# A change to a kernel

A Trainium2 kernel in Tile for eight cores. Each change is traced through the code before it is run; then its result is given, and at the end why.

## The inputs

From the reference program:

~~~python
D_MODEL = 1024
BATCH = 1
SEQ = 512
DEPTH = 2
N_MEM = 256
HEAD_DIM = 64
ROPE_DIM = HEAD_DIM // 4
ROPE_THETA = 500000.0
RMS_EPS = 1e-6
N_TOK_HEADS = 12
N_MEM_HEADS = 4
MIX_WIDTH = (N_TOK_HEADS + N_MEM_HEADS) * HEAD_DIM
MEM_Q = N_MEM_HEADS * HEAD_DIM
D_FF = ((8 * D_MODEL // 3 + 255) // 256) * 256
Q_BLOCK = 128
DSA_KV_RANK = 128
DSA_NOPE = HEAD_DIM - ROPE_DIM
IDX_HEADS = 8
IDX_DIM = 64
DSA_TOPK_MAX = 256
DSA_COLS = [N_TOK_HEADS * HEAD_DIM, DSA_KV_RANK, ROPE_DIM,
            IDX_HEADS * IDX_DIM, IDX_DIM, IDX_HEADS, MEM_Q]
NSA_GROUPS = 2
NSA_HPG = N_TOK_HEADS // NSA_GROUPS
CMP_LEN = 32
CMP_STRIDE = 16
CMP_HIDDEN = 128
SLC_LEN = 64
SLC_TOP_MAX = 16
WIN = 512
NSA_Q_BLOCK = 64
FORCE_SCORE = 1e9
NSA_KV = NSA_GROUPS * HEAD_DIM
NSA_COLS = [N_TOK_HEADS * HEAD_DIM, NSA_KV, NSA_KV, NSA_KV, NSA_KV, NSA_KV, NSA_KV,
            N_TOK_HEADS * 3, MEM_Q]
N_A = (DEPTH + 1) // 2
N_B = DEPTH // 2
kernel_name = "hybrid_dsa_nsa_memory_trunk"
def setup_float32(seed: int = 0) -> dict:
    key = jax.random.key(0)
    ks = jax.random.split(key, 24)
    def w(k, shape, fan_in):
        return jax.random.normal(k, shape, jnp.float32) * fan_in ** -0.5
    def gain(k, shape):
        return 1.0 + 0.02 * jax.random.normal(k, shape, jnp.float32)
    return {
        "x": jax.random.normal(ks[0], (BATCH, SEQ, D_MODEL), jnp.float32),
        "mem": jax.random.normal(ks[1], (BATCH, N_MEM, D_MODEL), jnp.float32),
        "attn_norm": gain(ks[2], (DEPTH, D_MODEL)),
        "mem_norm": gain(ks[3], (DEPTH, D_MODEL)),
        "ffn_norm": gain(ks[4], (DEPTH, D_MODEL)),
        "final_norm": gain(ks[5], (D_MODEL,)),
        "dsa_w_in": w(ks[6], (N_A, D_MODEL, sum(DSA_COLS)), D_MODEL),
        "dsa_ckv_norm": gain(ks[7], (N_A, DSA_KV_RANK)),
        "dsa_w_uk": w(ks[8], (N_A, DSA_KV_RANK, DSA_NOPE), DSA_KV_RANK),
        "dsa_w_uv": w(ks[9], (N_A, DSA_KV_RANK, HEAD_DIM), DSA_KV_RANK),
        "nsa_w_in": w(ks[10], (N_B, D_MODEL, sum(NSA_COLS)), D_MODEL),
        "nsa_cmp_pos_k": 0.1 * jax.random.normal(ks[11], (N_B, CMP_LEN, HEAD_DIM), jnp.float32),
        "nsa_cmp_pos_v": 0.1 * jax.random.normal(ks[12], (N_B, CMP_LEN, HEAD_DIM), jnp.float32),
        "nsa_cmp_k_w1": w(ks[13], (N_B, CMP_LEN * HEAD_DIM, CMP_HIDDEN), CMP_LEN * HEAD_DIM),
        "nsa_cmp_k_w2": w(ks[14], (N_B, CMP_HIDDEN, HEAD_DIM), CMP_HIDDEN),
        "nsa_cmp_v_w1": w(ks[15], (N_B, CMP_LEN * HEAD_DIM, CMP_HIDDEN), CMP_LEN * HEAD_DIM),
        "nsa_cmp_v_w2": w(ks[16], (N_B, CMP_HIDDEN, HEAD_DIM), CMP_HIDDEN),
        "mem_w_kv": w(ks[17], (DEPTH, D_MODEL, 2 * MEM_Q), D_MODEL),
        "w_o": w(ks[18], (DEPTH, MIX_WIDTH, D_MODEL), MIX_WIDTH),
        "ffn_w_in": w(ks[19], (DEPTH, D_MODEL, 2 * D_FF), D_MODEL),
        "ffn_w_down": w(ks[20], (DEPTH, D_FF, D_MODEL), D_FF),
    }
def setup_float32(seed=0):
    import zlib
    import numpy as np
    out = dict(_drawn_inputs(seed))
    spreads = {}
    factors = {'attn_norm': 2.761,
     'mem_norm': 8.0,
     'ffn_norm': 2.759,
     'final_norm': 7.303,
     'dsa_ckv_norm': 8.0,
     'nsa_cmp_pos_k': 8.0,
     'nsa_cmp_pos_v': 8.0}
    for name, (base, spread) in spreads.items():
        noise = np.random.default_rng([zlib.crc32(name.encode()), seed]).standard_normal(out[name].shape)
        drawn = base * np.exp(spread * noise) if base else spread * noise
        out[name] = __import__('jax').numpy.asarray(drawn.astype(out[name].dtype))
    for name, factor in factors.items():
        out[name] = (out[name] * factor).astype(out[name].dtype)
    return out
def setup_inputs():
    return {k: jnp.asarray(v).astype(jnp.bfloat16) for k, v in setup_float32(0).items()}
~~~

## The kernel

This version passes the check below. Parts that the changes do not touch are left out, as marked.

~~~python
import math
import numpy as np
import ml_dtypes
from concourse import mybir
import concourse.bass as bass
from concourse.kernels.custom_comms.mesh import tile_mesh_allgather_device, tile_mesh_alltoall_device
F32 = mybir.dt.float32
BF = mybir.dt.bfloat16
H16 = mybir.dt.float16
ACT = mybir.ActivationFunctionType
ALU = mybir.AluOpType
AX = mybir.AxisListType
# ... lines 13 to 50 left out
def kernel(tc, ins, outs):
    nc = tc.nc
    V, S, P, T, Y = nc.vector, nc.scalar, nc.gpsimd, nc.tensor, nc.sync
# ... lines 54 to 58 left out
    d_jm = nc.inline_tensor((np.arange(96)[:, None] % 6 == np.arange(6)[None, :]).astype(np.float32), name="jm")
    d_rot = nc.inline_tensor(n_rot, name="rot")
    d_idf = nc.inline_tensor(eye, name="idf")
    rows = np.arange(768)
# ... lines 63 to 68 left out
    with tc.sbuf_pool(name="sb", bufs=1) as sb, tc.sbuf_pool(name="rot", bufs=2) as rot, tc.sbuf_pool(name="rot3", bufs=3) as rot3, \
# ... lines 70 to 75 left out
        def px(shape, dt=F32):
            return ps1.tile(shape, dt, name="x", tag="x")
        def pt(shape, dt=F32):
            return ptile("t", shape, dt)
        def pS(shape=(128, 512)):
            return ps4.tile(list(shape), F32, name="S", tag="S")
        def sbt(name, shape, dt=F32, tag=None):
            return sb.tile(shape, dt, name=name, tag=tag or name)
        warm = sbt("warm", [1, 2])
        V.memset(warm[:], 0.0)
        S.activation(out=warm[:], in_=warm[:], func=ACT.Exp)
# ... lines 87 to 93 left out
        S.dma_start(out=idf[:], in_=d_idf[:])
        load_x(Y, 0)
        S.dma_start(out=gall[0:16, :], in_=ins["attn_norm"].rearrange("a (k p) -> (a k) p", p=128))
# ... lines 97 to 102 left out
        S.dma_start(out=tab2[:], in_=d_tab[bass.ds(pid, 1)].rearrange("o u c -> (o u) c"))
# ... lines 104 to 123 left out
        ent = sbt("ent", [128, 384], BF)
# ... lines 125 to 127 left out
        jm = sbt("jm", [96, 6])
        Y.dma_start(out=jm[:], in_=d_jm[:])
        rotm = sbt("rotm", [128, 128], H16)
        Y.dma_start(out=rotm[:], in_=d_rot[:])
        idb = sbt("idb", [128, 128], BF)
        V.tensor_copy(out=idb[:], in_=idf[:])
        idh = sbt("idh", [128, 128], H16)
        V.tensor_copy(out=idh[:], in_=idf[:])
# ... lines 136 to 142 left out
        V.tensor_tensor(out=istk[:], in0=idf[:, 0:64], in1=idf[:, 64:128], op=ALU.add)
# ... lines 144 to 166 left out
        V.tensor_copy(out=gT[:, 0:16], in_=gps[:])
# ... lines 168 to 170 left out
        V.tensor_tensor(out=xgf[:], in0=xps[:], in1=gbc(0, 64), op=ALU.mult)
        xhl = sbt("xhl", [128, 8, 128], BF)
        S.copy(out=xhl[:, :, 0:64], in_=xgf[:])
        V.tensor_tensor(out=xhl[:, :, 64:128], in0=xgf[:], in1=xhl[:, :, 0:64], op=ALU.subtract)
        ss0 = sbt("ss0", [64, 1])
        junk = sbt("junk", [128, 1024], BF)
        S.activation(out=junk[0:64, :], in_=xt[:], func=ACT.Square, accum_out=ss0[:])
        V.tensor_scalar(out=ss0[:], in0=ss0[:], scalar1=1.0 / 1024, scalar2=EPS, op0=ALU.mult, op1=ALU.add)
# ... lines 179 to 181 left out
        V.tensor_scalar(out=rs8[:], in0=rs0[0:64, :], scalar1=0.125, scalar2=None, op0=ALU.mult)
        xT = sbt("xT0", [128, 8, 64], F32, "xr0")
        S.copy(out=xT[:], in_=xps[:])
        x16 = sbt("x16", [128, 8, 64], H16)
        V.tensor_copy(out=x16[:], in_=xgf[:])
# ... lines 187 to 191 left out
        for k in range(8):
            T.matmul(p1[:, 144:216], lhsT=xhl[:, k, :], rhs=w0[:, k, 1424:1496], start=k == 0, stop=k == 7)
        for k in range(8):
            T.matmul(p1[:, 0:144], lhsT=xhl[:, k, :], rhs=w0[:, k, 768:912], start=k == 0, stop=k == 7)
        c1 = sbt("c1", [64, 216])
        comb(c1[:], p1[:], 216, "c1t")
        V.tensor_scalar(out=c1[:], in0=c1[:], scalar1=rs0[:], scalar2=None, op0=ALU.mult)
        rope(V, c1[:, 144:208].unsqueeze(1), c1[:, 144:208].unsqueeze(1), 1, "rki")
        ks = sbt("ks", [64, 2, 2, 64], H16)
        kin_ = c1[:, 144:208].unsqueeze(1).to_broadcast([64, 2, 64])
        S.copy(out=ks[:, 0], in_=kin_)
        V.tensor_tensor(out=ks[:, 1], in0=kin_, in1=ks[:, 0], op=ALU.subtract)
        kps = pt([128, 2, 64], H16)
# ... lines 205 to 207 left out
        V.tensor_copy(out=kiT[:], in_=kps[:].rearrange("p a t -> p (a t)"))
        kiAll = sbt("kiAll", [128, 8, 128], H16)
        tile_mesh_allgather_device(tc, kiAll[:], kiT[:], "R p f -> S p R f", replica_groups=GROUPS)
        gps2 = pt([128, 56], BF)
        T.transpose(gps2[:], gall[:], idb[0:56, 0:56])
        S.copy(out=gT[:, 16:56], in_=gps2[:, 16:56])
        ssm = sbt("ssm", [128, 2])
        for a in range(2):
            S.activation(out=junk[:], in_=memt[:, a, :], func=ACT.Square, accum_out=ssm[:, a:a + 1])
        rsm = sbt("rsm", [128, 2])
        P.tensor_scalar(out=rsm[:], in0=ssm[:], scalar1=1.0 / 1024, scalar2=EPS, op0=ALU.mult, op1=ALU.add)
        rsqrt(rsm[:], rsm[:], 2)
        Dm = sbt("Dm", [128, 2, 128], H16)
        for a in range(2):
            S.activation(out=Dm[:, a, :], in_=idf[:], func=ACT.Copy, scale=rsm[:, a:a + 1])
        memT = sbt("memT", [128, 8, 256], H16, "hA0")
        for kk in range(4):
# ... lines 225 to 228 left out
            S.copy(out=memT[:, 2 * kk:2 * kk + 2, :], in_=mp[:])
# ... lines 230 to 233 left out
        V.tensor_scalar(out=sg[:], in0=c1[:, 208:216], scalar1=0.0, scalar2=2.0, op0=ALU.is_ge, op1=ALU.mult)
        V.tensor_scalar(out=sg[:], in0=sg[:], scalar1=-1.0, scalar2=None, op0=ALU.add)
        wabs = sbt("wabs", [64, 8])
        V.scalar_tensor_tensor(out=wabs[:], in0=c1[:, 208:216], scalar=8 ** -0.5 * 64 ** -0.5, in1=sg[:], op0=ALU.mult, op1=ALU.mult)
        V.tensor_scalar(out=wabs[:], in0=wabs[:], scalar1=rs0[:], scalar2=None, op0=ALU.mult)
        p2 = px([128, 512])
        for k in range(8):
            T.matmul(p2[:], lhsT=xhl[:, k, :], rhs=w0[:, k, 912:1424], start=k == 0, stop=k == 7)
# ... lines 242 to 244 left out
        V.tensor_tensor(out=qi[:], in0=qi[:], in1=wabs[:].unsqueeze(2).to_broadcast([64, 8, 64]), op=ALU.mult)
        qs = sbt("qs", [64, 8, 2, 64], H16)
        S.copy(out=qs[:, :, 0, :], in_=qi[:])
        V.tensor_tensor(out=qs[:, :, 1, :], in0=qi[:], in1=qs[:, :, 0, :], op=ALU.subtract)
        qps = pt([128, 8, 64], H16)
# ... lines 250 to 252 left out
        S.copy(out=qiT[:], in_=qps[:].rearrange("p h d -> p (h d)"))
        wps = pt([128, 8])
# ... lines 255 to 260 left out
        V.tensor_tensor(out=Wd[:], in0=istk[:].unsqueeze(1).to_broadcast([128, 4, 64]), in1=wsel[:].unsqueeze(2).to_broadcast([128, 4, 64]), op=ALU.mult)
        ss2 = sbt("ss2", [64, 1])
        S.activation(out=junk[0:64, 0:128], in_=c1[:, 0:128], func=ACT.Square, accum_out=ss2[:])
        rs2 = sbt("rs2", [64, 1])
        V.tensor_scalar(out=rs2[:], in0=ss2[:], scalar1=1.0 / 128, scalar2=EPS, op0=ALU.mult, op1=ALU.add)
        rsqrt(rs2[:], rs2[:], 1)
        ckn = sbt("ckn", [64, 128], H16)
        V.scalar_tensor_tensor(out=ckn[:], in0=c1[:, 0:128], scalar=rs2[:], in1=gck[:], op0=ALU.mult, op1=ALU.mult)
        cps = pt([128, 64], H16)
        T.transpose(cps[:], ckn[:], idh[0:64, 0:64])
        ckT = sbt("ckT", [128, 64], H16)
        S.copy(out=ckT[:], in_=cps[:])
# ... lines 273 to 275 left out
        V.tensor_copy(out=kv16[:, 16:128], in_=kvp[:])
        rope(V, kv16[:, 0:64].unsqueeze(1), c1[:, 128:144].unsqueeze(1), 1, "rkr")
        kvt = pt([128, 64], H16)
        T.transpose(kvt[:], kv16[:], idh[0:64, 0:64])
        pay = sbt("pay", [128, 64], H16)
        S.copy(out=pay[:], in_=kvt[:])
        kvAll = sbt("kvAll", [128, 8, 64], H16)
        tile_mesh_allgather_device(tc, kvAll[:], pay[:], "R p f -> S p R f", replica_groups=GROUPS)
        mq = px([128, 256])
# ... lines 285 to 287 left out
        S.copy(out=kvm[:], in_=mq[:])
# ... lines 289 to 291 left out
        V.tensor_scalar(out=cb[:], in0=posr2[0:64, 0:512], scalar1=tab[:, 32:33], scalar2=NEG, op0=ALU.is_gt, op1=ALU.mult)
        cb2 = sbt("cb2", [128, 256])
        V.tensor_scalar(out=cb2[:], in0=posr2[:, 0:256], scalar1=tab2[:, 33:34], scalar2=NEG, op0=ALU.is_gt, op1=ALU.mult)
# ... lines 295 to 297 left out
        for hp in range(4):
            lp = pS()[:]
            T.matmul(lp, lhsT=qiT[:, 128 * hp:128 * hp + 128], rhs=kin1, start=True, stop=False)
            T.matmul(lp, lhsT=qiT[:, 128 * hp:128 * hp + 128], rhs=kin2, start=False, stop=True)
            r = rot3.tile([128, 2, 512], H16, name="R%d" % hp, tag="npT" if hp % 2 else "npp")
            S.activation(out=r[:, 0], in_=lp, func=ACT.Relu)
            V.scalar_tensor_tensor(out=r[:, 1], in0=lp, scalar=0.0, in1=r[:, 0], op0=ALU.max, op1=ALU.subtract)
            R.append(r)
        hps = [po([128, 256]), px([128, 256])]
        for half in range(2):
            b = 64 * half
            for hp in range(4):
                for a in range(2):
                    T.matmul(hps[half][b:b + 64, :], lhsT=Wd[:, hp, :], rhs=R[hp][:, a, 256 * half:256 * half + 256], start=hp + a == 0, stop=hp + a == 4)
        sc2 = sbt("sc2", [128, 256])
        for half in range(2):
            b = 64 * half
            V.tensor_tensor(out=sc2[b:b + 64, :], in0=hps[half][b:b + 64, :], in1=cb2[b:b + 64, :], op=ALU.add)
        sps = pt([64, 512])
        for hp in range(4):
            for a in range(2):
                T.matmul(sps[:], lhsT=Wd[:, hp, :], rhs=R[hp][:, a], start=hp + a == 0, stop=hp + a == 4)
        sp1 = sbt("sp1", [64, 512], F32, "xgf")
        S.copy(out=sp1[:], in_=sps[:])
        sc = cb
        P.tensor_tensor(out=sc[:], in0=sp1[:], in1=cb[:], op=ALU.add)
# ... lines 324 to 336 left out
        S.activation(out=q16[:, 0:512], in_=p3[0][0:64, :], func=ACT.Identity, scale=rs8[:])
        S.activation(out=q16[:, 512:1024], in_=p3[1][0:64, :], func=ACT.Identity, scale=rs8[:])
        qh = q16[:, 0:768].rearrange("p (h d) -> p h d", d=64)
        rope(P, qh, qh, 12, "rq")
        qtp = pt([64, 12, 64], H16)
# ... lines 342 to 344 left out
        S.copy(out=qT[:], in_=qtp[:].rearrange("d h t -> d t h"))
        qTf = qT[:].rearrange("d t h -> d (t h)")
        def mem_values(l):
            vm = sbt("vm%d" % l, [128, 2, 4, 64], H16)
            vp = pt([128, 2, 4, 64], H16)
# ... lines 350 to 352 left out
            S.copy(out=vm[:], in_=vp[:])
# ... lines 354 to 357 left out
        def u_reduce(u):
            n, nk, nr = u["n"], u["nk"], u["rows"]
            u["mn"] = rot3.tile([128, 2], F32, name="amn")
            V.tensor_reduce(out=u["mn"][0:nr, 0:n], in_=u["sp"][0:nr, 0:n * nk].rearrange("p (m k) -> p m k", m=n), axis=AX.X, op=ALU.max, negate=True)
        def u_exp(u):
            n, nk, nr = u["n"], u["nk"], u["rows"]
            u["pp"] = rot3.tile([128, 512], H16, name="npp", tag="npp")
            u["ls"] = rot3.tile([128, 2], F32, name="als")
            for m in range(n):
                S.activation(out=u["pp"][0:nr, nk * m:nk * m + nk], in_=u["sp"][0:nr, nk * m:nk * m + nk], func=ACT.Exp, bias=u["mn"][0:nr, m:m + 1], accum_out=u["ls"][0:nr, m:m + 1])
        def u_diag(u):
            n, nr = u["n"], u["rows"]
# ... lines 370 to 372 left out
            for m in range(n):
                D = u["D"][0:nr, m, 0:nr]
                if u.get("shadow"):
                    S.activation(out=D, in_=idh[0:nr, 0:nr], func=ACT.Copy, scale=rl[0:nr, m:m + 1])
                elif u["gate"]:
                    P.tensor_scalar(out=D, in0=idh[0:nr, 0:nr], scalar1=rl[0:nr, m:m + 1], scalar2=u["gate"][m], op0=ALU.mult, op1=ALU.mult)
                else:
                    V.tensor_scalar(out=D, in0=idh[0:nr, 0:nr], scalar1=rl[0:nr, m:m + 1], scalar2=None, op0=ALU.mult)
        def u_T(u):
            n, nk, nr = u["n"], u["nk"], u["rows"]
            u["tp"] = pt([128, 4, 128])
            for b in range(n * nk // 128):
                T.matmul(u["tp"][:, b, 0:nr], lhsT=u["pp"][0:nr, 128 * b:128 * b + 128], rhs=u["D"][0:nr, 128 * b // nk, 0:nr], start=True, stop=True)
        def u_copy(u, eng):
# ... lines 387 to 393 stand in the diff
            for i in range(min(3, n)):
# ... lines 395 to 413 stand in the diff
                if k >= 2:
                    units[k - 2]["pv"](units[k - 2]["pT"])
                for f in extras.get(k, ()):
                    f()
            for k in (n - 2, n - 1):
                units[k]["pv"](units[k]["pT"])
        def mem_units(l, qm, oT, vm):
            b0 = 64 * l
            mo = []
            def unit(pr):
# ... lines 424 to 426 left out
                def pv(pT):
                    if pr == 0:
                        mo.append(po([128, 2, 128]))
                    for c in range(2):
                        T.matmul(mo[0][:, pr, :], lhsT=vm[:, c, 2 * pr:2 * pr + 2, :].rearrange("p a d -> p (a d)"), rhs=pT[:, c, :], start=c == 0, stop=c == 1)
                    if pr == 1:
                        for half in range(2):
                            b = 64 * half
                            S.copy(out=oT[b:b + 64, 6:8, :], in_=mo[0][b:b + 64, :, b:b + 64])
                return {"n": 1, "nk": 256, "rows": 128, "scores": scores, "pv": pv, "gate": None}
            return [unit(0), unit(1)]
        oT0 = sbt("oT0", [128, 8, 64], H16)
        vm0 = mem_values(0)
        mqt = pt([64, 4, 64], H16)
# ... lines 441 to 443 left out
        S.copy(out=qm0[:], in_=mqt[:])
        vm1 = mem_values(1)
        def gate(dst, src):
            P.tensor_copy(out=dst, in_=src)
# ... lines 448 to 450 left out
        def load_wo(l, after):
# ... lines 452 to 454 left out
            wo.append(w)
        def load_ffn(l, after):
# ... lines 457 to 468 left out
            wg.append(g)
            wd.append(d)
# ... lines 471 to 479 left out
        for kv, nm in enumerate(("k", "v")):
            Y.dma_start(out=w2[:, kv, :], in_=ins["nsa_cmp_%s_w2" % nm][0])
            Y.dma_start(out=pe[:, kv, :], in_=ins["nsa_cmp_pos_%s" % nm][0])
        def load_w1(after):
            for kv in range(2):
                gate(w1[0:1, kv, 0, 0:1], after)
            for kv, nm in enumerate(("k", "v")):
                Y.dma_start(out=w1[:, kv], in_=ins["nsa_cmp_%s_w1" % nm][0].rearrange("(q p) h -> p q h", p=128))
# ... lines 488 to 492 left out
        HS = (slice(0, 32), slice(32, 64))
        def rstd(sq, n, nm, pp=px):
            sp = pp([64, 1])
            for k in range(8):
                T.matmul(sp[0:n, :], lhsT=sq[:, k, :], rhs=onesb[:], start=k == 0, stop=k == 7)
            rs = sbt(nm + "rs", [64, 1])
            V.tensor_scalar(out=rs[0:n, :], in0=sp[0:n, :], scalar1=1.0 / 1024, scalar2=EPS, op0=ALU.mult, op1=ALU.add)
            rsqrt(rs[0:n, :], rs[0:n, :], 1)
            return rs
        def gained(out, xT, gi):
            V.tensor_tensor(out=out, in0=xT, in1=gbc(gi, 32), op=ALU.mult)
        def warmup(src, rhs, n):
            wp = pt([64, 512])
# ... lines 506 to 516 stand in the diff
            xa = sbt(nm + "xa", [128, 8, 32], F32, "xa%d" % h)
            V.tensor_tensor(out=xa[:], in0=xin, in1=pp[:], op=ALU.add)
            n = 256 + 64 * h
            hT = rsn[l] if h else sbt(nm + "h", [128, n], BF, "fh0")
            gained(hT[:, 0:256].rearrange("p (k t) -> p k t", t=32), xa[:], 4 + l)
            hA = sbt("hA%d%d" % (l, h), [128, 8, n], BF, "hA%d" % h)
            tile_mesh_allgather_device(tc, hA[:], hT[:], "R p f -> S p R f", replica_groups=GROUPS)
            sq = sbt(nm + "sq", [128, 8, 32], BF, "nsq%d" % h)
            S.activation(out=sq[:], in_=xa[:], func=ACT.Square)
            pq = pt
            dg = sbt(nm + "dg", [32, 32], F32, "fdg%d" % h)
            def scales():
                r1 = rstd(sq, 32, nm, pq)
                V.tensor_scalar(out=dg[:], in0=idf[0:32, 0:32], scalar1=r1[0:32, :], scalar2=None, op0=ALU.mult)
                if h:
                    rs0A = sbt("rs0A%d" % l, [128, 8, 32], F32, "cb2")
                    V.tensor_tensor(out=rs0A[:], in0=hA[:, :, 256:288], in1=hA[:, :, 288:320], op=ALU.add)
                    rsA = sbt("rsA%d" % l, [128, 8, 32], F32, "sc2")
                    rsv[l] = [rs0A[:], rsA[:]]
            def spread():
                rs = pq([128, 32])
                T.matmul(rs[:], lhsT=onesf[0:32, :], rhs=dg[:], start=True, stop=True)
                if h:
                    r128 = sbt("r128%d" % l, [128, 32], F32, "r128")
                    S.copy(out=r128[:], in_=rs[:])
                    tile_mesh_allgather_device(tc, rsv[l][1], r128[:], "R p f -> S p R f", replica_groups=GROUPS)
                else:
                    hN = sbt("f%d1h" % l, [128, 320], BF, "fh1")
                    S.copy(out=hN[:, 256:288], in_=rs[:])
# ... lines 546 to 549 left out
            elif defer:
                late0.append(lambda: (scales(), spread()))
# ... lines 552 to 556 left out
        late0 = []
        rsn = [None, None]
        rsv = [None, None]
        def ffn(l, sts, between=None):
# ... lines 561 to 571 left out
            def evac(h, c):
# ... lines 573 to 578 left out
                S.activation(out=th[0:n], in_=gr[0:n], func=ACT.Tanh, scale=0.5)
# ... lines 580 to 582 left out
                V.scalar_tensor_tensor(out=act[h][0:n, c, :].rearrange("p (r t) -> p r t", t=32), in0=th[0:n], scalar=1.0, in1=ur[0:n], op0=ALU.add, op1=ALU.mult)
            def down(h):
                part = sbt("part%d%d" % (l, h), [128, 8, 8, 32], BF, ("part", "part2")[h])
                for mm in range(4):
                    dp = (px if mm % 2 else po)([128, 2, 256])
# ... lines 588 to 592 left out
                    src = dp[:].rearrange("p q (s u) -> p s q u", u=32)
                    (S.copy if mm % 2 else V.tensor_copy)(out=part[:, :, 2 * mm:2 * mm + 2, :], in_=src)
# ... lines 595 to 597 left out
            def recv(h):
                yp = pt([128, 8, 32])
                for r in range(8):
                    T.matmul(yp[:].rearrange("p k t -> p (k t)"), lhsT=idb[:], rhs=sent[h][1][:, r, :], start=r == 0, stop=r == 7)
                xb = sbt("xb%d%d" % (l, h), [128, 8, 32], F32, "xb%d" % h)
                V.tensor_tensor(out=xb[:], in0=sts[h][0][:], in1=yp[:], op=ALU.add)
                return xb
# ... lines 605 to 627 left out
        vp = pt([128, 4, 64], H16)
        for i in range(4):
            T.transpose(vp[:, i], vN[64:128, i].rearrange("d r p -> d (r p)"), idh[64:128, 64:128])
        S.copy(out=Vd[:], in_=vp[:].unsqueeze(2).to_broadcast([128, 4, 2, 64]))
# ... lines 632 to 634 left out
        V.tensor_scalar(out=mc0[:], in0=posr2[0:64, 0:128], scalar1=tab[:, 32:33], scalar2=NEG, op0=ALU.is_gt, op1=ALU.mult)
        st = [None, None]
        def dsa_unit(i, s):
            nk = 128 * i + 128
            cols = slice(192 * i + 96 * s, 192 * i + 96 * s + 96)
# ... lines 640 to 642 left out
            def pv(pT):
                if s == 0 and i % 2 == 0:
                    OO.append(po([128, 2, 2, 96]))
                for b in range(i + 1):
                    T.matmul(OO[i // 2][:, i % 2, s, :], lhsT=Vd[:, b].rearrange("p a d -> p (a d)"), rhs=pT[:, b, 0:96], start=b == 0, stop=b == i)
            return {"n": 1, "nk": nk, "rows": 96, "scores": scores, "pv": pv, "gate": None}
        def dsa_half(h):
            Of = OO[h][:].rearrange("p a s n -> p (a s n)")
            for par in range(2):
# ... lines 652 to 658 stand in the diff
        run(shadow, dve=lambda k: False)
        mvp = pt([64, 128])
        T.matmul(mvp[:], lhsT=idf[64:128, 64:128], rhs=m8[64:128, :], start=True, stop=True)
        mg = sbt("mg", [64, 128])
        V.tensor_tensor(out=mg[:], in0=mvp[:], in1=m8[0:64, ::-1], op=ALU.max)
        thr = sbt("thr", [64, 1])
        V.tensor_reduce(out=thr[:], in_=mg[:], axis=AX.X, op=ALU.min)
        V.tensor_scalar(out=thr[:], in0=thr[:], scalar1=-1e29, scalar2=None, op0=ALU.max)
        Mb = sbt("Mb", [64, 512], BF)
        V.tensor_scalar(out=Mb[:], in0=sc[:], scalar1=thr[:], scalar2=NEG, op0=ALU.is_lt, op1=ALU.mult)
        run([dsa_unit(i, s) for i in (1, 2, 3) for s in range(2)], {3: [lambda: dsa_half(0)]})
        dsa_half(1)
        load_w1(st[1][1][0:1, 0, 0, 0:1])
        rc = sbt("rc", [128, 2, 8, 10], H16)
        for kv in range(2):
            for half in range(2):
                pp = pt([128, 32], BF)
                T.transpose(pp[64 * half:64 * half + 64, :], pe[:, kv, :], idb[0:32, 0:32])
                for ab in range(2):
                    S.copy(out=rc[64 * half:64 * half + 64, kv, :, 8 + ab],
                           in_=pp[64 * half:64 * half + 64, :].rearrange("d (ab p h) -> d ab p h", ab=2, h=2)[:, ab, :, half])
        mcb = sbt("mcb", [128, 544], BF)
        V.tensor_scalar(out=mcb[:], in0=posr2[:], scalar1=tab2[:, 32:33], scalar2=NEG, op0=ALU.is_gt, op1=ALU.mult)
        ENGINES = {mybir.EngineType.PE, mybir.EngineType.Activation, mybir.EngineType.DVE}
        with tc.manual_schedule(engines=ENGINES):
            x0, last, fin0 = ffn(0, st, lambda rcv: load_wn(rcv[0:1, 0, 0:1]))
            warmup(last[0][:, 0, 0, :], wd[0][:, 0, 0:512], 12)
        def layer1():
            hn = sbt("hn", [128, 8, 64], H16)
            sq1 = sbt("sq1", [128, 8, 64], BF)
            xb.append(x0)
            for h in range(2):
                if h:
                    xb.append(fin0())
                gained(hn[:, :, HS[h]], xb[h][:], 1)
                S.activation(out=sq1[:, :, HS[h]], in_=xb[h][:], func=ACT.Square)
            def projT(dst, cols, src):
                for k in range(8):
                    T.matmul(dst, lhsT=cols(k), rhs=src[:, k, :], start=k == 0, stop=k == 7)
            def wcol(lo, n):
                return lambda k: wn[:, k, lo:lo + n]
# ... lines 700 to 702 left out
            kvp1 = pt([128, 4, 64])
            qc = [pS(), pS()]
            mr = [pS(), pS()]
            ccv = mr[1][:, 0:128].rearrange("p (a t) -> p a t", t=64)
            for b in range(4):
                projT(kvp1[:, b, :], wcol(1024 + 128 * b, 128), hn)
            rb = px([128, 64])
            T.matmul(rb[:], lhsT=onesf[:], rhs=dg[:], start=True, stop=True)
            for c in range(4):
                projT(qc[c // 3][:, 64 * (c % 3):64 * (c % 3) + 64], wcol(128 * c, 128), hn)
            rsB = sbt("rsB", [128, 64])
            S.copy(out=rsB[:], in_=rb[:])
            def bc(ap, n):
                return ap.unsqueeze(1).to_broadcast([128, n, 64])
            pay1 = sbt("pay1", [128, 4, 64], H16)
            V.tensor_tensor(out=pay1[:], in0=kvp1[:], in1=bc(rsB[:], 4), op=ALU.mult)
            hn2 = sbt("hn2", [128, 8, 64], H16)
            P.tensor_tensor(out=hn2[:], in0=hn[:], in1=bc(rsB[:], 8), op=ALU.mult)
            payk = pay1[:].rearrange("p (b x) t -> p b x t", x=2)[:, :, 0]
            kr = pt([128, 2, 64])
            T.matmul(kr[:], lhsT=rotm[:], rhs=payk, start=True, stop=True)
            for c in range(4, 6):
                projT(qc[c // 3][:, 64 * (c % 3):64 * (c % 3) + 64], wcol(128 * c, 128), hn)
# ... lines 726 to 729 left out
            qw = sbt("qw", [128, 64, 6], H16)
            for g in range(2):
                for par in range(2):
                    S.copy(out=qw[64 * g:64 * g + 64].rearrange("p t (c q) -> p q c t", q=2)[:, par],
                           in_=qc[g][64 * par:64 * par + 64, 0:192].rearrange("p (c t) -> p c t", t=64))
            ta = sbt("rka1", [128, 2, 64])
            V.tensor_tensor(out=ta[:], in0=payk, in1=bc(tabT[:, 0], 2), op=ALU.mult)
            tb = sbt("rkb1", [128, 2, 64])
            V.tensor_tensor(out=tb[:], in0=kr[:], in1=bc(tabT[:, 1], 2), op=ALU.mult)
            V.tensor_tensor(out=payk, in0=ta[:], in1=tb[:], op=ALU.add)
            kvA = sbt("kvA", [128, 8, 256], H16, "rcv")
# ... lines 741 to 754 stand in the diff
            qa = sbt("rqa1", [128, 64, 6], F32, "xgf")
            V.tensor_tensor(out=qa[:], in0=qw[:], in1=qb(tabR[:, 0]), op=ALU.mult)
            qs_ = sbt("rqb1", [128, 64, 6], F32, "junk")
            V.tensor_tensor(out=qs_[:], in0=mr[0][:, 0:384].rearrange("p (t j) -> p t j", j=6), in1=qb(tabR[:, 1]), op=ALU.mult)
# ... lines 759 to 784 stand in the diff
                for ab in range(2):
# ... lines 786 to 798 stand in the diff
                b0 = 64 * g
                cols = slice(96 * i, 96 * i + 96)
                T.matmul(dst, lhsT=qTr[b0:b0 + 64, cols], rhs=kvn[b0:b0 + 64, 2 * br, 0:i + 1], start=True, stop=False)
# ... lines 802 to 808 stand in the diff
                    for br in range(2):
                        nsa_score(sp[0:96, nk * br:nk * br + nk], g, i, br)
                def pv(pT):
                    if i == 0 and g == 0:
                        OG.append(po([128, 2, 2, 96]))
                    for br in range(2):
                        nsa_pv(pT, br * (i + 1), g, i, br)
                return {"n": 2, "nk": nk, "rows": 96, "scores": scores, "pv": pv, "gate": [grow[:, i, g, 1 + br:2 + br] for br in range(2)]}
            def nsa_unit(g, i, br):
                nk = 128 * i + 128
                def scores(sp):
                    nsa_score(sp[0:96, 0:nk], g, i, br)
                def pv(pT):
# ... lines 822 to 827 stand in the diff
            def values(br):
                vp = pt([128, 4, 128], H16)
                for i in range(4):
                    T.transpose(vp[:, i], vN1[:, br, i].rearrange("d r p -> d (r p)"), idh[:])
                for hh in range(2):
                    src = vp[:, 2 * hh:2 * hh + 2].rearrange("p i (g d) -> p (i g) d", g=2).unsqueeze(2).to_broadcast([128, 4, 2, 64])
# ... lines 834 to 841 stand in the diff
            P.memset(pre[:], 0.0)
            def cmp_pre():
                ab = ABA[:].rearrange("p r (kv ab c) -> p r kv ab c", kv=2, ab=2)
                lo = ab[:, :, :, 0, 0:8].rearrange("p r kv m -> p kv m r")
                hi = ab[:, :, :, 1, 0:8].rearrange("p r kv m -> p kv m r")
                V.tensor_tensor(out=pre[:, :, :, 0:7], in0=lo[:, :, :, 0:7], in1=hi[:, :, :, 1:8], op=ALU.add)
# ... lines 848 to 854 stand in the diff
                V.tensor_tensor(out=gx[:], in0=pf, in1=pf, op=ALU.mult)
                gxs["gx"], gxs["pf"] = gx, pf
            def cmp_gx1():
                gx, pf = gxs["gx"], gxs["pf"]
                V.tensor_scalar(out=gx[:], in0=gx[:], scalar1=0.044715, scalar2=1.0, op0=ALU.mult, op1=ALU.add)
                V.tensor_tensor(out=gx[:], in0=gx[:], in1=pf, op=ALU.mult)
            def cmp_act():
                S.activation(out=gxs["gx"][:], in_=gxs["gx"][:], func=ACT.Tanh, scale=math.sqrt(2 / math.pi))
            def cmp_gy():
                gx, pf = gxs["gx"], gxs["pf"]
                gy = sbt("gy", [128, 2, 2, 32], H16)
                V.scalar_tensor_tensor(out=gy[:].rearrange("p a g c -> p a (g c)"), in0=gx[:], scalar=1.0, in1=pf, op0=ALU.add, op1=ALU.mult)
                gxs["gy"] = gy
            kcT = sbt("kcT", [128, 2, 31], H16)
            P.memset(kcT[:], 0.0)
            def cmp_kv():
                gy = gxs["gy"]
                vcd = sbt("vcd", [31, 2, 2, 64], H16)
                kq = px([128, 160])
# ... lines 874 to 877 left out
                for g in range(2):
                    S.activation(out=kcT[64 * g:64 * g + 64, g, :], in_=kq[64 * g:64 * g + 64, 0:31], func=ACT.Copy, scale=0.5)
                S.activation(out=vcd[:], in_=kq[0:31, 32:160].rearrange("p (g d) -> p g d", g=2).unsqueeze(2).to_broadcast([31, 2, 2, 64]), func=ACT.Copy, scale=0.5)
                gxs["k"], gxs["v"] = kcT, vcd
            pcT = sbt("pcT", [31, 2, 4, 96], H16)
# ... lines 883 to 887 left out
            def cmp_scores():
                css.append(px([128, 8, 32]))
                for g in range(2):
                    for i in range(4):
                        cols = slice(96 * i, 96 * i + 96)
                        T.matmul(css[0][0:96, 4 * g + i, 0:31], lhsT=qTc[:, cols], rhs=kcT[:, g, :], start=True, stop=False)
                        T.matmul(css[0][0:96, 4 * g + i, 0:31], lhsT=ent[:, cols], rhs=mcb[:, 512:543], start=False, stop=True)
            def cmp_max():
                V.tensor_reduce(out=mn[:], in_=css[0][0:96, :, 0:31], axis=AX.X, op=ALU.max, negate=True)
                V.tensor_scalar(out=mn[:], in0=mn[:], scalar1=1e29, scalar2=None, op0=ALU.min)
            def cmp_sub():
                V.tensor_tensor(out=pc[:], in0=css[0][0:96, :, 0:31], in1=mn[:].unsqueeze(2).to_broadcast([96, 8, 31]), op=ALU.add)
            def cmp_exp():
                S.activation(out=pc[:], in_=pc[:], func=ACT.Exp)
            def cmp_sum():
                V.tensor_reduce(out=ls[:], in_=pc[:], axis=AX.X, op=ALU.add)
                V.tensor_scalar(out=ls[:], in0=ls[:], scalar1=1e-30, scalar2=None, op0=ALU.max)
            def cmp_rec():
                V.reciprocal(out=ls[:], in_=ls[:])
                V.tensor_tensor(out=ls[:].rearrange("p (g i) -> p g i", g=2), in0=grow[:, :, :, 0].rearrange("p i g -> p g i"), in1=ls[:].rearrange("p (g i) -> p g i", g=2), op=ALU.mult)
            def cmp_norm():
                V.tensor_tensor(out=ph[:], in0=pc[:], in1=ls[:].unsqueeze(2).to_broadcast([96, 8, 31]), op=ALU.mult)
            def cmp_T():
                tcp = px([31, 8, 96], H16)
# ... lines 912 to 951 stand in the diff
            layer1()
        def final(h, xf):
            sq = sbt("fin%dsq" % h, [128, 8, 32], BF, "nsq%d" % h)
            S.activation(out=sq[:], in_=xf[:], func=ACT.Square)
            yg = sbt("yg%d" % h, [128, 8, 32], H16)
            gained(yg[:], xf[:], 6)
            yp = pt([32, 8, 128], H16)
            for k in range(8):
# ... lines 960 to 962 left out
            S.activation(out=y[:, 0:512], in_=yp[:, 0:4].rearrange("p k d -> p (k d)"), func=ACT.Copy, scale=rsf[0:32, :])
# ... lines 964 to 969 left out
        with tc.manual_schedule(engines=ENGINES):
            x0, last, fin1 = ffn(1, st1)
            final(0, x0)
            final(1, fin1())
~~~

## The check

Each version is built for the chip and then run in the instruction-level simulator with its race detector on. The run must end, and the outputs must be finite and agree with the reference within bounds. A version can fail by a data race, a semaphore race, a deadlock, NaN or inf, wrong values, a read of memory that it has not written, or a refusal by the build. The simulator fills memory that was never written with NaN and refuses most reads of bytes that still belong to an earlier tile. Tile gives a tile its slot at its first write; tiles of one tag take their slots in the order in which the code first writes them, while other ready work may be reordered; a deadlock over slots is found when the kernel is built.

## Change 1, to the kernel above

~~~diff
--- before.py
+++ after.py
@@ -387,7 +387,7 @@
             nb, nr = u["n"] * u["nk"] // 128, u["rows"]
             u["pT"] = rot3.tile([128, 4, 128], H16, name="npT", tag="npT")
             eng(out=u["pT"][:, 0:nb, 0:nr], in_=u["tp"][:, 0:nb, 0:nr])
-        def run(units, extras={}, first={}, dve=lambda k: k % 3 == 2):
+        def run(units, extras={}, first={}, dve=lambda k: k % 3 == 2, begin=None):
             n = len(units)
             for i in range(min(4, n)):
                 u_scores(units[i])
@@ -395,19 +395,21 @@
                 u_reduce(units[i])
                 if i < 2:
                     u_exp(units[i])
+            if begin:
+                begin()
             u_diag(units[0])
             for f in extras.get(-1, ()):
                 f()
             for k in range(n):
                 u_T(units[k])
-                for f in first.get(k, ()):
-                    f()
                 if k + 1 < n:
                     u_diag(units[k + 1])
                 if k + 3 < n:
                     u_reduce(units[k + 3])
                 if k + 2 < n:
                     u_exp(units[k + 2])
+                for f in first.get(k, ()):
+                    f()
                 u_copy(units[k], V.tensor_copy if dve(k) else S.copy)
                 if k + 4 < n:
                     u_scores(units[k + 4])
@@ -506,11 +508,13 @@
             m = src.shape[-1]
             for _ in range(n):
                 T.matmul(wp[0:m, 0:rhs.shape[-1]], lhsT=src, rhs=rhs, start=True, stop=True)
-        def mix(l, h, oT, xin, defer=False, before=None):
-            pp = px([128, 8, 32])
-            for m in range(8):
+        def out_proj(l, h, oT, ms=range(8), pp=None):
+            pp = pp or px([128, 8, 32])
+            for m in ms:
                 for kk in range(8):
                     T.matmul(pp[:, m, :], lhsT=wo[l][:, kk, 128 * m:128 * m + 128], rhs=oT[:, kk, HS[h]], start=kk == 0, stop=kk == 7)
+            return pp
+        def mix(l, h, pp, xin, defer=False, before=None):
             if before:
                 before()()
             nm = "f%d%d" % (l, h)
@@ -652,7 +656,7 @@
                 b = 64 * par
                 src = Of[b:b + 64, :].rearrange("d (t hp q) -> d hp t q", hp=6, q=2)[:, :, :, par]
                 (S.copy if par else V.tensor_copy)(out=oT0[b:b + 64, 0:6, HS[h]], in_=src)
-            st[h] = mix(0, h, oT0, xT[:, :, HS[h]])
+            st[h] = mix(0, h, out_proj(0, h, oT0), xT[:, :, HS[h]])
         shadow = mem_units(0, qm0, oT0, vm0) + [dsa_unit(0, 0), dsa_unit(0, 1)]
         for u in shadow:
             u["shadow"] = True
@@ -741,14 +745,14 @@
             tile_mesh_allgather_device(tc, kvA[:], pay1[:].rearrange("p b t -> p (b t)"), "R p f -> S p R f", replica_groups=GROUPS)
             def qb(ap):
                 return ap.unsqueeze(2).to_broadcast([128, 64, 6])
+            for kv in range(2):
+                projT(ccv[:, kv], wcol(768 + 128 * kv, 128), hn2)
+            T.matmul(mr[0][:, 0:384], lhsT=rotm[:], rhs=qw[:].rearrange("p t j -> p (t j)"), start=True, stop=True)
             for c in range(2):
                 projT(mr[1][:, 128 + 64 * c:192 + 64 * c], wcol(1572 + 128 * c, 128), hn2)
-            for kv in range(2):
-                projT(ccv[:, kv], wcol(768 + 128 * kv, 128), hn2)
             gp = pt([64, 36])
             for k in range(8):
                 T.matmul(gp[:], lhsT=hn2[:, k, :], rhs=wn[:, k, 1536:1572], start=k == 0, stop=k == 7)
-            T.matmul(mr[0][:, 0:384], lhsT=rotm[:], rhs=qw[:].rearrange("p t j -> p (t j)"), start=True, stop=True)
             qTc_ = sbt("qTc", [128, 64, 6], H16)
             P.tensor_tensor(out=qTc_[:], in0=qw[:], in1=qb(rsB8[:]), op=ALU.mult)
             qTr_ = sbt("qTr", [128, 64, 6], H16)
@@ -759,26 +763,18 @@
             V.tensor_tensor(out=qTr_[:], in0=qa[:], in1=qs_[:], op=ALU.add)
             qTc = qTc_[:].rearrange("p t j -> p (t j)")
             qTr = qTr_[:].rearrange("p t j -> p (t j)")
-            qm1 = sbt("qm1", [128, 4, 64], H16)
-            qmv_ = qm1[64:128].rearrange("p (c q) t -> p q c t", q=2)
-            for par in range(2):
-                S.activation(out=qmv_[:, par], in_=mr[1][64 * par:64 * par + 64, 128:256].rearrange("p (c t) -> p c t", t=64), func=ACT.Copy, scale=0.125)
             for kv in range(2):
                 for half in range(2):
                     for g in range(2):
                         src = ccv[64 * g:64 * g + 64, kv].rearrange("d (i p h) -> d p i h", i=4, h=2)[:, :, :, half]
                         S.copy(out=rc[64 * half:64 * half + 64, kv, :, 4 * g:4 * g + 4], in_=src)
+            qm1 = sbt("qm1", [128, 4, 64], H16)
+            qmv_ = qm1[64:128].rearrange("p (c q) t -> p q c t", q=2)
+            for par in range(2):
+                S.activation(out=qmv_[:, par], in_=mr[1][64 * par:64 * par + 64, 128:256].rearrange("p (c t) -> p c t", t=64), func=ACT.Copy, scale=0.125)
             gsb = sbt("gsb", [64, 36], H16)
             S.activation(out=gsb[:], in_=gp[:], func=ACT.Tanh, scale=0.5)
             V.tensor_scalar(out=gsb[:], in0=gsb[:], scalar1=0.5, scalar2=0.5, op0=ALU.mult, op1=ALU.add)
-            gw = pt([96, 4, 2, 6, 3])
-            for i in range(4):
-                T.matmul(gw[:, i].rearrange("p g j b -> p (g j b)"), lhsT=ent[0:64, 96 * i:96 * i + 96], rhs=gsb[:], start=True, stop=True)
-            gm = sbt("gm", [96, 4, 2, 3, 6])
-            V.tensor_tensor(out=gm[:].rearrange("p i g b j -> p (i g) b j"), in0=gw[:].rearrange("p i g j b -> p (i g) b j"),
-                            in1=jm[:].unsqueeze(1).unsqueeze(1).to_broadcast([96, 8, 3, 6]), op=ALU.mult)
-            grow = sbt("grow", [96, 4, 2, 3])
-            V.tensor_reduce(out=grow[:].rearrange("p i g b -> p (i g b)"), in_=gm[:].rearrange("p i g b j -> p (i g b) j"), axis=AX.X, op=ALU.add)
             oT1 = sbt("oT1", [128, 8, 64], H16)
             ap_ = px([128, 2, 2, 10])
             for kv in range(2):
@@ -786,13 +782,11 @@
                     for q in range(8):
                         T.matmul(ap_[:, kv, ab, :], lhsT=w1[:, kv, 8 * ab + q, :], rhs=rc[:, kv, q, :], start=q == 0, stop=q == 7)
             AB = sbt("AB", [128, 2, 2, 10])
-            V.tensor_copy(out=AB[:], in_=ap_[:])
+            S.copy(out=AB[:], in_=ap_[:])
             ABA = sbt("ABA", [128, 8, 40], F32, "qit")
             tile_mesh_allgather_device(tc, ABA[:], AB[:].rearrange("p a b c -> p (a b c)"), "R p f -> S p R f", replica_groups=GROUPS)
             load_wo(1, ABA[0:1, 0, 0:1])
             load_ffn(1, ABA[0:1, 0, 0:1])
-            bia = sbt("bia", [128, 2])
-            V.tensor_tensor(out=bia[:], in0=AB[:, :, 0, 8], in1=AB[:, :, 1, 9], op=ALU.add)
             kvn = kvA[:].rearrange("d r (b i p) -> d b i r p", b=4, i=4)
             OG = []
             def nsa_score(dst, g, i, br):
@@ -802,7 +796,17 @@
                 T.matmul(dst[:, 128 * i:128 * i + 128], lhsT=ent[b0:b0 + 64, cols], rhs=mcb[b0:b0 + 64, 128 * i:128 * i + 128], start=False, stop=True)
             def nsa_pv(pT, n, g, i, br):
                 for b in range(i + 1):
-                    T.matmul(OG[i // 2][:, g, i % 2, :], lhsT=Vn[:, br, b, g].rearrange("p a d -> p (a d)"), rhs=pT[:, n + b, 0:96], start=br + b == 0, stop=br == 1 and b == i)
+                    T.matmul(OG[i // 2][:, g, i % 2, :], lhsT=Vn[:, br, b, g].rearrange("p a d -> p (a d)"), rhs=pT[:, n + b, 0:96], start=br + b == 0 and (i < 2 or (g, i) == (0, 2)), stop=i < 2 and br == 1 and b == i)
+            grow = sbt("grow", [96, 4, 2, 3])
+            def gates():
+                gw = pt([96, 4, 2, 6, 3])
+                for i in range(4):
+                    T.matmul(gw[:, i].rearrange("p g j b -> p (g j b)"), lhsT=ent[0:64, 96 * i:96 * i + 96], rhs=gsb[:], start=True, stop=True)
+                gm = sbt("gm", [96, 4, 2, 3, 6])
+                V.tensor_tensor(out=gm[:].rearrange("p i g b j -> p (i g) b j"), in0=gw[:].rearrange("p i g j b -> p (i g) b j"),
+                                in1=jm[:].unsqueeze(1).unsqueeze(1).to_broadcast([96, 8, 3, 6]), op=ALU.mult)
+                V.tensor_reduce(out=grow[:].rearrange("p i g b -> p (i g b)"), in_=gm[:].rearrange("p i g b j -> p (i g b) j"), axis=AX.X, op=ALU.add)
+                V.tensor_copy(out=vN1[:, 0], in_=kvA[:, :, 64:128].rearrange("d r (i p) -> d i r p", i=4))
             def nsa_pair(g, i):
                 nk = 128 * i + 128
                 def scores(sp):
@@ -822,6 +826,8 @@
                     if g == 0 and i == 2 and br == 0:
                         OG.append(po([128, 2, 2, 96]))
                     nsa_pv(pT, 0, g, i, br)
+                    if br:
+                        oc_mm(OG[1][:, g, i - 2, :], g, slice(i, i + 1), False, (g, i) == (1, 3))
                 return {"n": 1, "nk": nk, "rows": 96, "scores": scores, "pv": pv, "gate": [grow[:, i, g, 1 + br:2 + br]]}
             Vn = sbt("Vn", [128, 2, 4, 2, 2, 64], H16, "rcv2")
             vN1 = sbt("vN1", [128, 2, 4, 8, 16], H16, "qs")
@@ -834,8 +840,7 @@
                     dst = Vn[:, br, 2 * hh:2 * hh + 2].rearrange("p i g a d -> p (i g) a d")
                     (S.copy if hh else V.tensor_copy)(out=dst, in_=src)
             units = [nsa_pair(0, 0), nsa_pair(1, 0), nsa_pair(0, 1), nsa_pair(1, 1)] + mem_units(1, qm1, oT1, vm1)
-            units += [nsa_unit(g, i, br) for i in (2, 3) for g in range(2) for br in range(2)]
-            V.tensor_copy(out=vN1[:, 0], in_=kvA[:, :, 64:128].rearrange("d r (i p) -> d i r p", i=4))
+            units += [nsa_unit(g, i, br) for br in range(2) for i in (2, 3) for g in range(2)]
             S.copy(out=vN1[:, 1], in_=kvA[:, :, 192:256].rearrange("d r (i p) -> d i r p", i=4))
             gxs = {}
             pre = sbt("pre", [128, 2, 8, 8])
@@ -848,7 +853,9 @@
                 V.tensor_tensor(out=pre[:].rearrange("p kv (g i) r -> p kv g i r", g=2)[:, :, :, 0:3, 7],
                                 in0=lo.rearrange("p kv (g i) r -> p kv g i r", g=2)[:, :, :, 0:3, 7],
                                 in1=hi.rearrange("p kv (g i) r -> p kv g i r", g=2)[:, :, :, 1:4, 0], op=ALU.add)
+            bia = sbt("bia", [128, 2])
             def cmp_gx0():
+                V.tensor_tensor(out=bia[:], in0=AB[:, :, 0, 8], in1=AB[:, :, 1, 9], op=ALU.add)
                 pf = pre[:].rearrange("p kv m r -> p kv (m r)")
                 V.tensor_tensor(out=pf, in0=pf, in1=bia[:].unsqueeze(2).to_broadcast([128, 2, 64]), op=ALU.add)
                 gx = sbt("gx", [128, 2, 64])
@@ -912,40 +919,39 @@
                 for a in range(8):
                     T.transpose(tcp[:, a, :], ph[:, a, :], idh[0:96, 0:96])
                 S.copy(out=pcT[:].rearrange("p g i n -> p (g i) n"), in_=tcp[:])
-            oS = sbt("oS", [128, 1, 6, 64], F32, "xhl")
-            def nsa_evac(h):
+            oS = sbt("oS", [128, 6, 64], F32, "xhl")
+            def nsa_rows(t, par):
+                return t[64 * par:64 * par + 64].rearrange("d g (t hp q) -> d g hp t q", hp=3, q=2)[..., par]
+            def nsa_heads(t, h, par):
+                return t[64 * par:64 * par + 64, 0:6, HS[h]].rearrange("d (g hp) t -> d g hp t", g=2)
+            def nsa_evac(dst, h):
                 for par in range(2):
-                    b = 64 * par
-                    for g in range(2):
-                        src = OG[h][b:b + 64, g].rearrange("d a n -> d (a n)").rearrange("d (t hp q) -> d hp t q", hp=3, q=2)[:, :, :, par]
-                        V.tensor_copy(out=oS[b:b + 64, 0, 3 * g:3 * g + 3, HS[h]], in_=src)
-            def nsa_oc(h):
+                    V.tensor_copy(out=nsa_heads(dst, h, par), in_=nsa_rows(OG[h][:].rearrange("d g a n -> d g (a n)"), par))
+            def oc_mm(dst, g, tiles, start, stop=True):
+                T.matmul(dst, lhsT=gxs["v"][:, g].rearrange("p a d -> p (a d)"),
+                         rhs=pcT[:, g, tiles, :].rearrange("p a n -> p (a n)"), start=start, stop=stop)
+            def nsa_oc0():
                 oc = px([128, 2, 192])
                 for g in range(2):
-                    T.matmul(oc[:, g], lhsT=gxs["v"][:, g].rearrange("p a d -> p (a d)"),
-                             rhs=pcT[:, g, 2 * h:2 * h + 2, :].rearrange("p a n -> p (a n)"), start=True, stop=True)
-                return oc
-            def nsa_add(h, oc, og=None):
+                    oc_mm(oc[:, g], g, slice(0, 2), True)
+                oc0.append(oc)
+            def nsa_add0():
                 for par in range(2):
-                    b = 64 * par
-                    for g in range(2):
-                        def rows(t):
-                            return t[b:b + 64, g].rearrange("d (t hp q) -> d hp t q", hp=3, q=2)[:, :, :, par]
-                        hs = (slice(b, b + 64), slice(3 * g, 3 * g + 3), HS[h])
-                        other = oS[hs[0], 0, hs[1], hs[2]] if og is None else rows(og[:].rearrange("d g a n -> d g (a n)"))
-                        V.tensor_tensor(out=oT1[hs], in0=other, in1=rows(oc), op=ALU.add)
+                    V.tensor_tensor(out=nsa_heads(oT1, 0, par), in0=nsa_heads(oS, 0, par), in1=nsa_rows(oc0[0], par), op=ALU.add)
             oc0 = []
-            oC = sbt("oC", [128, 2, 192], F32, "junk")
-            first = {3: [cmp_pre], 4: [cmp_gx0], 5: [cmp_gx1], 6: [cmp_act], 7: [cmp_gy], 10: [cmp_sub], 12: [cmp_norm], 13: [lambda: nsa_add(0, oc0[0])]}
+            def mix0():
+                st1[0] = mix(1, 0, out0[0], xb[0][:], defer=True)
+            out0 = []
+            first = {2: [cmp_pre], 3: [cmp_gx0, cmp_gx1], 4: [cmp_act, cmp_gy], 6: [lambda: nsa_evac(oS, 0)], 8: [cmp_sub], 10: [cmp_norm], 11: [nsa_add0]}
             extras = {
-                0: [lambda: values(0)], 1: [lambda: values(1)], 5: [lambda: nsa_evac(0)], 7: [cmp_kv], 8: [cmp_scores], 9: [cmp_max],
-                10: [cmp_exp], 11: [cmp_sum, cmp_rec], 12: [cmp_T, lambda: oc0.append(nsa_oc(0))],
-                13: [lambda: S.copy(out=oC[:], in_=nsa_oc(1)[:])],
+                0: [lambda: values(0)], 1: [lambda: values(1)], 4: [cmp_kv], 6: [cmp_scores], 7: [cmp_max],
+                8: [cmp_exp], 9: [cmp_sum, cmp_rec], 10: [cmp_T, nsa_oc0],
+                11: [lambda: out0.append(out_proj(1, 0, oT1, range(4)))],
+                12: [lambda: out_proj(1, 0, oT1, range(4, 8), out0[0]), mix0],
             }
-            run(units, extras, first)
-            nsa_add(1, oC, OG[1])
-            st1[0] = mix(1, 0, oT1, xb[0][:], defer=True)
-            st1[1] = mix(1, 1, oT1, xb[1][:], before=late0.pop)
+            run(units, extras, first, begin=gates)
+            nsa_evac(oT1, 1)
+            st1[1] = mix(1, 1, out_proj(1, 1, oT1), xb[1][:], before=late0.pop)
         st1 = [None, None]
         xb = []
         with tc.manual_schedule(engines=ENGINES):
~~~

### Trace

1. The hunks, in order.
 - `run`: new argument `begin`, called before `u_diag(units[0])`. The `first` callbacks move from just after `u_T` to just before `u_copy`.
 - `mix` is split: `out_proj` fills one `px` tile `[128, 8, 32]`, and `mix` takes that tile.
 - `dsa_half` passes `out_proj(0, h, oT0)`.
 - Projections: `ccv` and the `rotm` matmul into `mr[0]` come earlier; the memory-query projection into `mr[1][:, 128:256]` comes later.
 - The `rc` copies go before `qm1`; the `gw`/`gm`/`grow` block leaves this place.
 - `AB` is copied by `S`; `bia` moves into `cmp_gx0`.
 - `nsa_pv` gets new start/stop flags; `gates()` is added.
 - `nsa_unit.pv` adds `oc_mm` into `OG[1]`; units are ordered by `br` first; the `vN1[:, 0]` copy moves into `gates`.
 - `oS` loses a dimension; `oC` goes; evacuation, compressed output and the schedule tables are rewritten; `mix(1, 0)` runs inside `run`.

2. `begin` and `gates`. Who writes `grow` before its first read? `gates` writes it with `V.tensor_reduce`, and `begin()` stands before `u_diag(units[0])`, the first use of `scalar2=u["gate"][m]`. The units built earlier hold only access patterns. `vN1` and `kvA` are bound before `run(..., begin=gates)` is called. `vN1[:, 0]` is written there and first read by `values(0)` in `extras[0]`. `gw` is `[96, 4, 36]` in fp32, 576 bytes, inside a bank. Its operands `ent` and `gsb` come earlier in the code. `gp` is read by the tanh on `S` before `gw` is written, so it holds no `pt` slot across this. Closed.

3. The reordered projections share the bank of `mr[1]`. Each `projT` finishes its eight k steps before the next begins. The Trainium skill's PSUM page says a first matmul clears bits over the bank but not data, so the finished `ccv` columns survive the later starts for columns 128 to 255. The reads of `ccv` by `S` follow all these writes in the code. The `rotm` matmul reads `qw`, whose `S.copy` lines are earlier. Closed.

4. `S.copy(out=AB[:], in_=ap_[:])`: `S` may read PSUM. `ap_` needs `rc`, copied earlier on `S`, so there is no cycle on that queue. `bia` is written inside `cmp_gx0` immediately before its read. `AB` has its own tag and is still live. Closed.

5. Unit order: 0 to 3 are pairs, 4 and 5 memory, 6 to 9 are `br` 0 for (g,i) = (0,2), (1,2), (0,3), (1,3), and 10 to 13 are the same for `br` 1. So n = 14, and `pv` of unit u is called at k = u+2, the last two after the loop. `OG[1]` is appended at unit 6 (k = 8).

6. Do the flags on `OG[1]` lose partial sums now that four groups interleave in one bank? Its tile is 2·2·96 fp32, 1536 bytes, one bank. For i ≥ 2, start is true only with `br + b == 0` and `(g, i) == (0, 2)`: the very first matmul, covering all 128 output partitions. It clears the bank's bits. Unit 7 writes columns 192 to 287 with clear bits and overwrites; units 8 and 9 do so for their columns. Units 10 to 13 find bits set and add. This is the idiom the Trainium skill allows on its PSUM page: a start only on the first matmul in the bank, with disjoint columns. `OG[0]` keeps its start per pair, and both branches of a pair run in one `pv`, so each group is complete before the next start. Closed.

7. `oc_mm` in `pv` of `br` 1: lhsT is `[31, 128]`, rhs `pcT[:, g, i:i+1, :]` becomes `[31, 96]`, destination `[128, 96]`. It adds with start false onto set bits. Is `pcT` written by then? `cmp_T` is in `extras[10]`; the first such `pv` is unit 10 at k = 12. The last, (1,3), carries stop. The final lines read `OG[1]` only after unit 13. `ph` already carries gate and normalisation through `cmp_rec`, so no scale is missing. Closed.

8. The compressed chain: pre at `first[2]`, gx0 and gx1 at 3, act and gy at 4, then `cmp_kv` in `extras[4]`, which comes later in the same trip. Scores in `extras[6]`, max in `extras[7]`, sub `first[8]`, exp `extras[8]`, sum and reciprocal `extras[9]`, norm `first[10]`, T and `nsa_oc0` `extras[10]`. Each reads what an earlier entry wrote; `kcT` is written at 4 and read at 6.

9. `px` slots, taking the hardest case of a single slot: `ap_` is read by `AB`; `kq` is written and read inside `cmp_kv`; `css` lives from `extras[6]` to `first[8]`; `tcp` lives inside `cmp_T`; `oc` lives from `extras[10]` to `first[11]`; the `out_proj` tile lives from `extras[11]` to `mix0` in `extras[12]`. No two lifetimes overlap. In `mix`, `pq = pt`, so `rstd` takes no `px`. The next `out_proj(1, 1, ...)` begins after `V.tensor_tensor(out=xa[:], ..., in1=pp[:])` of `mix0`. Closed even for one slot.

10. `po` slots, likewise with one: `OG[0]` is last written at k = 5 (unit 3) and evacuated at `first[6]`, before `pv(units[4])` writes `mo` in the same trip. `mo` is read by `S.copy` at k = 7, and `OG[1]` is first written at k = 8. Closed. The earlier place of evacuation, `extras[5]`, is only shifted.

11. Does moving `first` stall `run`? `pre`'s input `ABA` depends only on work before `run`; no peer's `AB` waits for a later Vector step. `u_copy(k)` follows the callbacks, and the callbacks at k read nothing from `pT` of k. `nsa_add0` at 11 waits on `oc` from k = 10. No cycle appears.

12. Shapes of the rewritten evacuation. `nsa_rows` on `[128, 2, 192]` gives `[64, 2, 3, 32]`; `nsa_heads` gives `[64, 2, 3, 32]` from chunks 0 to 5. Three free dimensions with strides 192, 2, 6: is this legal for `tensor_tensor`? `cmp_pre` already has an unmergeable three-free-dimension input (strides 20, 4, 1 on `lo`), which agrees with the Trainium skill's note on three 3-D patterns. Chunk g·3+hp with parity on the partition half matches the removed per-g loop. The PSUM operand count is one. The `[..., par]` index with an ellipsis and `pp or px(...)` on a tile depend on the builder's Python objects, which are not printed.

13. `out_proj(1, 0, oT1, range(4))` at `extras[11]` reads `oT1[:, 0:8, 0:32]`. Chunks 0 to 5 come from `nsa_add0` at `first[11]`, chunks 6 and 7 from the memory `pv` at k = 7. `oS` half 0 was written at `first[6]`. `oc` covers tiles 0 and 1, 192 columns, 32 tokens. The other four m follow at 12 into the same tile; each start clears bits in that bank but leaves finished data. `wo[1]` is appended by `load_wo(1, ...)` before `run`.

14. `mix0` is inside the loop. `st1` and `xb` are bound before `layer1()` is called. Tags `xa0`, `fh0`, `nsq0`, `hA0` belonged to layer 0's first half, whose tiles are consumed by `mix` and `ffn(0, ...)`; no printed line after `first[11]` in `run` uses those tiles. `late0` gets its entry in `mix0` and is popped in `mix(1, 1)`, after `out_proj(1, 1)`, as before. `nsa_evac(oT1, 1)` writes columns 32 to 63 before that projection. `oC` leaving tag `junk` only frees space. Lines 546 to 549 and 552 to 556 are left out, but are unchanged.

15. Weighing. No printed line gives a fault. The riskiest new access is the interleaved accumulation in `OG[1]` with `oc_mm`, closed by `start=br + b == 0 and (i < 2 or (g, i) == (0, 2))` and by `cmp_T` at trip 10 against the first `oc_mm` at trip 12. The residual risk is builder syntax for the ellipsis and tile truth value, and groups read without their own stop. The forecast is a pass.

Verdict before the run: it passes the check (chance of passing: 84 in 100).

### Result

The version passed the check.

## Why change 1 passed

A near version read memory that it had not written, or went out of bounds:

~~~text
concourse.bass_interp.WorkerFailure: Worker process crashed during simulation: 1 (exit code 1), 2 (exit code 1), 3 (exit code 1), 4 (exit code 1), 5 (exit code 1), 6 (exit code 1), 7 (exit code 1), 8 (exit code 1)
Worker 1 raised RuntimeError: Attempt to read data for psum tensor o_1708 (id: 105) accessed memory that's potentially conflicting with
- o_1265 (line 75, id: 78)
~~~

From that version to this one (the hunks that bear on the fault; 4 others are left out):

~~~diff
--- before.py
+++ after.py
@@ -944,5 +943,5 @@
                 st1[0] = mix(1, 0, out0[0], xb[0][:], defer=True)
             out0 = []
-            first = {2: [cmp_pre], 3: [cmp_gx0, cmp_gx1], 4: [cmp_act, cmp_gy], 5: [lambda: nsa_evac(oS, 0)], 8: [cmp_sub], 10: [cmp_norm], 11: [nsa_add0]}
+            first = {2: [cmp_pre], 3: [cmp_gx0, cmp_gx1], 4: [cmp_act, cmp_gy], 6: [lambda: nsa_evac(oS, 0)], 8: [cmp_sub], 10: [cmp_norm], 11: [nsa_add0]}
             extras = {
                 0: [lambda: values(0)], 1: [lambda: values(1)], 4: [cmp_kv], 6: [cmp_scores], 7: [cmp_max],
~~~

The place easiest to break is the first read of `OG[0]`. Inside trip k of `run`, the `first` callbacks come before `units[k - 2]["pv"](units[k - 2]["pT"])`, and the `extras` come after it. `OG[0]` is filled by the pairs, units 0 to 3, in trips 2 to 5. Unit 3, `nsa_pair(1, 1)`, writes `OG[0][:, 1, 1, :]` late in trip 5.

The version before the change had `nsa_evac(0)` in `extras[5]`, behind that write. The near version had `5: [lambda: nsa_evac(oS, 0)]` in `first`, ahead of it, so the copy read 96 columns that no matmul had yet written in this tile. Those bytes still belonged to an earlier tile of the `o` tag, and the message says so: a read of `o_1708` conflicts with `o_1265`. The message names only the tag, but the printed line that differs moves one read alone, that of `OG[0]`, which makes `o_1708` that tile.

The passing line is `6: [lambda: nsa_evac(oS, 0)]`. Trip 6 starts after all four pairs are written, and its `first` slot still precedes `pv(units[4])`, where `mo` takes a `po` tile.

The deciding rule, that most reads of bytes still belonging to an earlier tile are refused, comes from the check's statement and the message; the order comes from `run`.

On a chip. No chip run of this version is shown, and a pass in the simulator leaves that open.

The trace in hindsight. Step 10 decided it: "last written at k = 5 (unit 3) and evacuated at `first[6]`" is right, and it is the exact margin that the near version lacked. It did not remark that `first[5]` would precede unit 3's `pv`.

Step 12 has one false set of numbers: "strides 20, 4, 1 on `lo`". `ABA` is `[128, 8, 40]`, viewed as `r kv ab c`, so `lo` in the order kv, m, r has strides 20, 1, 40. It is still unmergeable, so that conclusion stands.

The pass settles the doubts over `[..., par]`, over `pp or px(...)`, and over groups in `OG[1]` without their own stop, as far as build and simulator go. Step 14 noted left-out lines, calling them unchanged. Its remark that `oC` leaving tag `junk` "only frees space" is inexact: a tag's slot has the size of its largest tile, and `junk` itself takes 2048 bytes per partition against 1536 for `oC`, so the slot keeps its size and only one user of it goes.

To carry over. When a callback moves between the slots before and after `pv` in a software-pipelined loop, find the trip and the place within it where the last unit writes the tile, and check that every read falls after that.
